# A change to a kernel

A Trainium2 kernel in Tile for eight cores. Each change is traced through the code before it is run; then its result is given, and at the end why.

## The inputs

From the reference program:

~~~python
D_MODEL = 1024
BATCH = 1
SEQ = 256
DEPTH = 1
MOBA_HEADS = 8
MOBA_HEAD_DIM = 64
MOBA_BLOCK = 256
MOBA_TOPK = 3
MOBA_Q_CHUNK = 64
DIFF_HEADS = 4
DIFF_HEAD_DIM = 64
ATTN_Q_BLOCK = 128
ROPE_THETA = 10000.0
N_GROUPS = 4
EXPERTS_PER_GROUP = 8
N_EXPERTS = N_GROUPS * EXPERTS_PER_GROUP
EXPERT_TOPK = 2
D_EXPERT = 512
NORM_EPS = 1e-6
NEG_INF = -1e30
MOBA_WIDTH = MOBA_HEADS * MOBA_HEAD_DIM
DIFF_QK_WIDTH = DIFF_HEADS * 2 * DIFF_HEAD_DIM
DIFF_V_WIDTH = DIFF_HEADS * 2 * DIFF_HEAD_DIM
_SEGMENTS = (MOBA_WIDTH, MOBA_WIDTH, MOBA_WIDTH, DIFF_QK_WIDTH, DIFF_QK_WIDTH, DIFF_V_WIDTH, D_MODEL, D_MODEL)
IN_WIDTH = sum(_SEGMENTS)
IN_SPLITS = tuple(int(s) for s in np.cumsum(_SEGMENTS)[:-1])
kernel_name = 'hybrid_moba_diffattn_hmoe_adaln'
_drawn_inputs = setup_float32
def setup_float32(seed: int = 0) -> dict:
    key = jax.random.key(0)
    ks = jax.random.split(key, 24)
    D = D_MODEL
    def nrm(k, shape, scale):
        return jax.random.normal(k, shape, jnp.float32) * scale
    return {
        'x': nrm(ks[0], (BATCH, SEQ, D), 1.0),
        'c': nrm(ks[1], (BATCH, D), 1.0),
        'w_ada': nrm(ks[2], (DEPTH, D, 6 * D), 0.5 * D ** -0.5),
        'b_ada': nrm(ks[3], (DEPTH, 6 * D), 0.02),
        'norm1_g': 1.0 + nrm(ks[4], (DEPTH, D), 0.02),
        'w_in': nrm(ks[5], (DEPTH, D, IN_WIDTH), D ** -0.5),
        'lambda_q1': nrm(ks[6], (DEPTH, DIFF_HEAD_DIM), 0.1),
        'lambda_k1': nrm(ks[7], (DEPTH, DIFF_HEAD_DIM), 0.1),
        'lambda_q2': nrm(ks[8], (DEPTH, DIFF_HEAD_DIM), 0.1),
        'lambda_k2': nrm(ks[9], (DEPTH, DIFF_HEAD_DIM), 0.1),
        'diff_subln_g': 1.0 + nrm(ks[10], (DEPTH, 2 * DIFF_HEAD_DIM), 0.02),
        'w_proj_moba': nrm(ks[11], (DEPTH, MOBA_WIDTH, D), MOBA_WIDTH ** -0.5),
        'w_proj_diff': nrm(ks[12], (DEPTH, DIFF_V_WIDTH, D), DIFF_V_WIDTH ** -0.5),
        'w_out': nrm(ks[13], (DEPTH, D, D), D ** -0.5),
        'norm2_g': 1.0 + nrm(ks[14], (DEPTH, D), 0.02),
        'w_group': nrm(ks[15], (DEPTH, D, N_GROUPS), D ** -0.5),
        'b_group': nrm(ks[16], (DEPTH, N_GROUPS), 0.01),
        'w_expert': nrm(ks[17], (DEPTH, D, N_EXPERTS), D ** -0.5),
        'b_expert': nrm(ks[18], (DEPTH, N_EXPERTS), 0.01),
        'w_gate': nrm(ks[19], (DEPTH, N_EXPERTS, D, D_EXPERT), D ** -0.5),
        'w_up': nrm(ks[20], (DEPTH, N_EXPERTS, D, D_EXPERT), D ** -0.5),
        'w_down': nrm(ks[21], (DEPTH, N_EXPERTS, D_EXPERT, D), D_EXPERT ** -0.5),
        'final_g': 1.0 + nrm(ks[22], (D,), 0.02),
    }
def setup_float32(seed=0):
    import zlib
    import numpy as np
    out = dict(_drawn_inputs(seed))
    spreads = {}
    factors = {'b_ada': 2.98,
     'norm1_g': 7.835,
     'lambda_q1': 64.0,
     'lambda_k1': 5.392,
     'lambda_q2': 4.232,
     'lambda_k2': 8.0,
     'diff_subln_g': 8.0,
     'norm2_g': 5.443,
     'b_group': 8.0,
     'b_expert': 8.0,
     'final_g': 8.065}
    for name, (base, spread) in spreads.items():
        noise = np.random.default_rng([zlib.crc32(name.encode()), seed]).standard_normal(out[name].shape)
        drawn = base * np.exp(spread * noise) if base else spread * noise
        out[name] = jnp.asarray(drawn.astype(out[name].dtype))
    for name, factor in factors.items():
        out[name] = (out[name] * factor).astype(out[name].dtype)
    return out
def setup_inputs():
    return {k: jnp.asarray(v).astype(jnp.bfloat16) for k, v in setup_float32(0).items()}
~~~

## The kernel

This version passes the check below.

~~~python
import numpy as np
from concourse import mybir, bass
from concourse.masks import make_identity, make_causal_mask, make_upper_triangular
AX = ("core_a", "core_b", "hbm")
GROUPS = [list(range(8))]
f32 = mybir.dt.float32
f16 = mybir.dt.float16
bf = mybir.dt.bfloat16
ALU = mybir.AluOpType
ACTF = mybir.ActivationFunctionType
XAX = mybir.AxisListType.X
def input_shard_spec():
    return {
        "w_ada": (None, AX, None),
        "c": (None, AX),
        "w_group": (None, AX, None),
        "w_expert": (None, AX, None),
        "w_gate": (None, AX, None, None),
        "w_up": (None, AX, None, None),
        "w_down": (None, AX, None, None),
    }
def bc(ap, axis, n):
    a = ap.unsqueeze(axis)
    shape = list(a.shape)
    shape[axis] = n
    return a.broadcast_to(shape)
def rope_consts():
    inv = 1.0 / (10000.0 ** (np.arange(0, 64, 2, dtype=np.float32) / 64))
    ang = np.arange(256, dtype=np.float32)[None, :] * inv[:, None].astype(np.float32)
    cos, sin = np.cos(ang), np.sin(ang)
    return np.stack([cos, sin], 1).astype(np.float32)
def kernel(tc, ins, outs):
    nc = tc.nc
    V, A, G, PE, SP = nc.vector, nc.scalar, nc.gpsimd, nc.tensor, nc.sync
    out = outs[0]
    def mm(o, l, r, s, e):
        return nc.tensor.matmul(o, l, r, start=s, stop=e)
    def exchange(pairs, **kw):
        with tc.collective(replica_groups=GROUPS, shared_outs=[d[:] for d, _ in pairs], sems=len(pairs)) as cc:
            incs = [cc.remote_dma_broadcast_einops(d[:], s[:], remote_sem=cc.sems[i], **kw) for i, (d, s) in enumerate(pairs)]
            return [cc.wait_inc(cc.sems[i], incs[i], acquire=[d[:]]) for i, (d, s) in enumerate(pairs)]
    with tc.sbuf_pool(name="sbo", bufs=1) as sbo, tc.sbuf_pool(name="sb", bufs=1) as sb, tc.psum_pool(name="ps", bufs=1) as ps:
        _n = [0]
        KB = 1024
        CAP, TOP = 64, 256
        place = {
            "wp": 0, "xg": 0, "ysp0": 4 * KB,  "ysp4": 6 * KB, "ysp6": 7 * KB, "yrp0": 8 * KB, "yrp4": 10 * KB, "yrp6": 11 * KB, "hid": 12 * KB, "fs": 14 * KB,
            "wo": 16 * KB, "ye0": 16 * KB, "ye1": 18 * KB, "sg": 20 * KB, "fo0": 24 * KB, "fo1": 26 * KB, "Sg": 28 * KB, "Sw": 29 * KB, "SwT": 30 * KB, "fgb": 31 * KB,
            "hh": 32 * KB, "hl": 36 * KB, "mg": 32 * KB, "x2": 34 * KB, "h2": 35 * KB, "h2h": 36 * KB, "hs0": 37 * KB, "hs1": 38 * KB,
            "ada": 40 * KB, "weu3": 40 * KB, "H0": 48 * KB, "H1": 50 * KB,
            "xs": 53 * KB, "hf": 16 * KB, "weg3": 53 * KB,
            "wi": 61 * KB, "wed3": 61 * KB,
        }
        def T(shape, dt, name):
            _n[0] += 1
            if name in place:
                return sbo.tile(shape, dt, name=f"{name}_{_n[0]}", tag=f"{name}_{_n[0]}", offset=place[name])
            return sb.tile(shape, dt, name=f"{name}_{_n[0]}", tag=f"{name}_{_n[0]}")
        def P(tag, shape, dt=f32):
            _n[0] += 1
            return ps.tile(shape, dt, name=f"p{tag}_{_n[0]}", tag=tag)
        def after(x, *ys):
            for y in ys:
                tc.add_manual_dep(x.ins, y.ins.name, mybir.DependencyInfo(mybir.DependencyClass.NoSync, mybir.DependencyReason.DATA), reason="order")
        pid = SP.partition_id()
        vpid = V.partition_id()
        tab = A.preload_act_table_set("natural_log_exp_and_others")
        eps = T([128, 1], f32, "eps")
        V.memset(eps[:], 1e-6)
        def rsqrt(o, i, scale):
            A.activation(o, i, ACTF.Ln, scale=scale, bias=eps[:])
            A.activation(o, o, ACTF.Exp, scale=-0.5)
        chain = []
        def load(o, i, back=None):
            d = SP.dma_start(out=o, in_=i)
            if back:
                if chain:
                    after(d, chain[-1])
                if len(chain) >= back:
                    tc.add_manual_dep(d.ins, chain[-back].ins.name, mybir.DependencyInfo(mybir.DependencyClass.Sync, mybir.DependencyReason.DATA), reason="pace")
                chain.append(d)
            return d
        win = ins["w_in"]
        crow = T([1, 128], bf, "crow")
        ada = T([128, 6144], bf, "ada")
        d0 = load(ada[:, 0:1024], ins["w_ada"][0, :, 0:1024])
        d1 = load(crow[:], ins["c"][:, :])
        d2 = load(ada[:, 1024:2048], ins["w_ada"][0, :, 1024:2048])
        after(d1, d0)
        after(d2, d1)
        xt = T([128, 2, 1024], bf, "xt")
        d4 = load(xt[:, 0, :], ins["x"][0, 0:128, :])
        d3 = load(xt[:, 1, :], ins["x"][0, 128:256, :])
        after(d3, d4)
        vra = T([24, 128], bf, "vra")
        after(d4, d2)
        ropes = T([32, 2, 256], f32, "ropes")
        wi = T([128, 8, 6, 64], bf, "wi")
        for i, j0, j1 in ((0, 0, 8), (1, 0, 8), (2, 0, 8)):
            rows = win[0, 128 * j0:128 * j1, :].rearrange("(k p) c -> p k c", p=128)
            dw = load(wi[:, j0:j1, 2 * i:2 * i + 2, :].rearrange("p k a c -> p k (a c)"), rows[:, :, bass.ds(pid * 128 + (pid // 4) * 1024 + 512 * i, 128)])
            after(dw, d3)
            d3 = dw
            if i + j0 == 0:
                for o, src in ((ropes[:], nc.inline_tensor(rope_consts(), name="rope_tab")[:, :, :]), (vra[0:16, :], ins["b_ada"][0, 0:2048].rearrange("(r p) -> r p", p=128)), (vra[16:24, :], ins["norm1_g"][0].rearrange("(r p) -> r p", p=128))):
                    dw = load(o, src)
                    after(dw, d3)
                    d3 = dw
        load(ada[:, 2048:4096], ins["w_ada"][0, :, 2048:4096], 3)
        vrb = T([57, 128], bf, "vrb")
        load(vrb[0:32, :], ins["b_ada"][0, 2048:6144].rearrange("(r p) -> r p", p=128))
        load(ada[:, 4096:6144], ins["w_ada"][0, :, 4096:6144], 3)
        load(vrb[32:40, :], ins["norm2_g"][0].rearrange("(r p) -> r p", p=128))
        load(vrb[40:41, :], ins["diff_subln_g"][:, :])
        wgt = T([128, 8, 256], bf, "wgt")
        load(wgt[:], win[0, :, bass.ds(pid * 256 + 3072, 256)].rearrange("(k p) c -> p k c", p=128), 3)
        lams = T([1, 4, 64], bf, "lams")
        rb = T([1, 36], bf, "rb")
        wrl = T([128, 36], bf, "wrl")
        fgr = T([8, 128], bf, "fgr")
        small = [(wrl[:, 0:4], ins["w_group"][0]), (wrl[:, 4:36], ins["w_expert"][0])]
        small += [(lams[:, i, :], ins[n][:, :]) for i, n in enumerate(("lambda_q1", "lambda_k1", "lambda_q2", "lambda_k2"))]
        small += [(rb[:, 0:4], ins["b_group"][:, :]), (rb[:, 4:36], ins["b_expert"][:, :])]
        small += [(fgr[:], ins["final_g"][:].rearrange("(r p) -> r p", p=128))]
        wp = T([128, 8, 1024], bf, "wp")
        for h in range(8):
            n = ("w_proj_moba", "w_proj_diff")[h // 4]
            load(wp[:, h, :], ins[n][0, 128 * (h % 4):128 * (h % 4) + 128], 4)
            load(*small[h])
        weg, weu, wed = [], [], []
        def load_gu(e):
            weg.append(T([128, 8, 512], bf, f"weg{e}"))
            weu.append(T([128, 8, 512], bf, f"weu{e}"))
            for w, n in ((weg, "w_gate"), (weu, "w_up")):
                for h in range(4):
                    load(w[e][:, 2 * h:2 * h + 2, :], ins[n][0, e, 256 * h:256 * h + 256].rearrange("(k p) c -> p k c", p=128), 4)
        dn = {0: [], 2: []}
        def load_down(e0):
            for e in (e0, e0 + 1):
                wed.append(T([128, 4, 1024], bf, f"wed{e}"))
            for h in range(2):
                for k in range(2):
                    for e in (e0, e0 + 1):
                        if e0 and h:
                            c = slice(512 + 256 * k, 768 + 256 * k)
                            for k0, k1 in (((0, 3), (3, 4)) if k and e == 3 else ((0, 4),)):
                                load(wed[e][:, k0:k1, c], ins["w_down"][0, e, 128 * k0:128 * k1, c].rearrange("(k p) c -> p k c", p=128), 4)
                        else:
                            dn[e0].append(load(wed[e][:, 2 * k:2 * k + 2, 512 * h:512 * h + 512], ins["w_down"][0, e, 256 * k:256 * k + 256, 512 * h:512 * h + 512].rearrange("(k p) c -> p k c", p=128), 4))
        ident = T([128, 128], f32, "ident")
        make_identity(nc, ident[:])
        identb = T([128, 128], bf, "identb")
        G.tensor_copy(identb[:], ident[:])
        ones = T([128, 128], f32, "ones")
        V.memset(ones[:], 1.0)
        onesb = T([128, 1], bf, "onesb")
        V.memset(onesb[:], 1.0)
        cmask = T([128, 384], bf, "cmask")
        V.memset(cmask[:], 0.0)
        make_causal_mask(nc, cmask[:, 0:128], mask_val=-1e30)
        V.tensor_copy(cmask[:, 256:384], cmask[:, 0:128])
        identh = T([128, 128], f16, "identh")
        V.tensor_copy(identh[:], ident[:])
        ustr = T([128, 128], bf, "ustr")
        make_upper_triangular(nc, ustr[:], val=1.0, diag=False)
        uinc = T([128, 128], bf, "uinc")
        make_upper_triangular(nc, uinc[:], val=1.0, diag=True)
        iota_i = T([128, 64], mybir.dt.int32, "iota_i")
        G.iota(iota_i[:], pattern=[[1, 64]], base=1, channel_multiplier=0)
        zerob = T([128, 512], bf, "zerob")
        zm = V.memset(zerob[:], 0.0)
        shift = T([128, 512], bf, "shift")
        V.memset(shift[:], 0.0)
        pwm = P("d", [128, 512])
        for i in range(18):
            w0 = mm(pwm[:, 0:128], zerob[:, 0:128], zerob[:, 0:128], True, True)
        pcc = P("a", [128, 1], bf)
        after(nc.tensor.transpose(pcc[:], crow[:], identb[0:1, 0:1]), w0)
        cc_ = T([128, 1], f32, "cc_")
        V.tensor_copy(cc_[:], pcc[:])
        cc_ = cc_[:]
        ce = T([128, 1], f32, "ce")
        cexp = A.activation(ce[:], cc_, ACTF.Exp, scale=-1.0)
        V.tensor_scalar(ce[:], ce[:], 1.0, None, ALU.add)
        V.reciprocal(ce[:], ce[:])
        V.tensor_tensor(ce[:], ce[:], cc_, ALU.mult)
        chl = T([128, 2], f16, "chl")
        V.tensor_copy(chl[:, 0:1], ce[:])
        chl_done = V.tensor_tensor(chl[:, 1:2], ce[:], chl[:, 0:1], ALU.subtract)
        early, late = [], []
        iota = T([128, 64], f32, "iota")
        qsum = T([128, 4, 32], f32, "qsum")
        early.append(V.tensor_reduce(qsum[:, 0, :], ident[:].rearrange("p (i t) -> p t i", i=4), XAX, ALU.add))
        for i in range(1, 4):
            early.append(V.tensor_copy(qsum[:, i, :], qsum[:, 0, :]))
        rsg = T([32, 4, 32], f32, "rsg")
        early.append(V.tensor_copy(rsg[:, 1::2, :], qsum[0:32, 1::2, :]))
        early.append(V.tensor_scalar(rsg[:, 0::2, :], qsum[0:32, 0::2, :], -1.0, None, ALU.mult))
        perm = T([128, 128], f32, "perm")
        pv, iv = (t_[:].rearrange("p (h a c) -> p h a c", h=2, a=2) for t_ in (perm, ident))
        late.append(V.tensor_copy(pv[:, :, 0, :], iv[:, :, 1, :]))
        late.append(V.tensor_copy(pv[:, :, 1, :], iv[:, :, 0, :]))
        late.append(V.tensor_copy(iota[:], iota_i[:]))
        fsel = T([8, 2, 4, 32], bf, "fsel")
        for h in range(2):
            late.append(V.tensor_copy(fsel[:, h], bc(identb[0:8, 4 * h:4 * h + 4], 2, 32)))
        late.append(V.tensor_copy(shift[:, 256:384], identb[:]))
        for d in early:
            after(d, chl_done)
        def warm(n, *prev):
            w = None
            for i in range(n):
                w2 = mm(pwm[:, 0:128], identb[:], identb[:], True, True)
                if w is None and prev:
                    after(w2, *prev)
                w = w2
            return w
        w1 = warm(14)
        def mods_part(c0, n, tag, extra=()):
            pm = P(tag, [128, n, 2])
            for j in range(n):
                last = mm(pm[:, j, :], ada[:, 128 * (c0 + j):128 * (c0 + j) + 128], chl[:], True, True)
            s = T([128, n], f32, "mods")
            red = V.tensor_reduce(s[:], pm[:], XAX, ALU.add)
            g = T([128, 8, n], f32, "modg")
            got = exchange([(g, s), *extra], repeat="R P F -> S P R F")
            return g, last, red, got[0]
        def mods_sum(g, n, bias, prev=None):
            m = T([128, n], f32, "modm")
            mred = V.tensor_reduce(m[:], g[:].rearrange("p r c -> p c r"), XAX, ALU.add)
            if prev is not None:
                after(mred, prev)
            V.tensor_tensor(m[:], m[:], bias, ALU.add)
            return m
        mg1, ml1, mr1, got1 = mods_part(0, 16, "b")
        w2 = warm(24, ml1)
        pva = P("c", [128, 24], bf)
        pvt = nc.tensor.transpose(pva[:], vra[:], identb[0:24, 0:24])
        after(pvt, w2)
        w2 = warm(5, pvt)
        prope = P("a", [128, 2, 256])
        for i, m in enumerate((qsum[0:32], rsg[:])):
            rm = mm(prope[:, i, :], m.rearrange("p i t -> p (i t)"), ropes[:, i, :], True, True)
            after(rm, w2)
            w2 = rm
        rope = T([128, 2, 256], f32, "rope")
        vca = T([128, 24], f32, "vca")
        vcopy = V.tensor_copy(vca[:], pva[:])
        ssq = T([128, 3], f32, "ssq")
        xs = T([128, 2, 1024], f32, "xs")
        xsT = [P(t, [128, 2, 256]) for t in "efgh"]
        sq0 = A.activation(xs[:, 0, :], xt[:, 0, :], ACTF.Square, accum_out=ssq[:, 0:1])
        after(sq0, cexp)
        xsq = V.scalar_tensor_tensor(xs[:, 1, 0:640], xt[:, 1, 0:640], 1.0, xt[:, 1, 0:640], ALU.mult, ALU.mult, accum_out=ssq[:, 1:2])
        after(A.activation(xs[:, 1, 640:1024], xt[:, 1, 640:1024], ACTF.Square, accum_out=ssq[:, 2:3]), sq0)
        after(xsq, mr1)
        ssum = V.tensor_tensor(ssq[:, 1:2], ssq[:, 1:2], ssq[:, 2:3], ALU.add)
        after(vcopy, ssum)
        r1 = T([128, 2], f32, "r1")
        rsqrt(r1[:], ssq[:, 0:2], 1.0 / 1024)
        for c0, c1 in ((0, 384), (384, 768)):
            xs0 = A.activation(xs[:, 0, c0:c1], xt[:, 0, c0:c1], ACTF.Copy, scale=r1[:, 0:1])
        xsc = vcopy
        for a, c0, c1 in ((1, 0, 512), (1, 512, 1024), (0, 768, 1024)):
            x_ = V.tensor_scalar(xs[:, a, c0:c1], xt[:, a, c0:c1], r1[:, a:a + 1], None, ALU.mult)
            after(x_, xsc)
            xsc = x_
        after(A.copy(rope[:], prope[:]), xs0)
        for j in range(8):
            for a in range(2):
                xtr = nc.tensor.transpose(xsT[j // 2][:, j % 2, 128 * a:128 * a + 128], xs[:, a, 128 * j:128 * j + 128], ident[:])
                if j == 0:
                    after(xtr, w2)
        m1 = mods_sum(mg1, 16, vca[:, 0:16], xsc)
        sh1 = m1[:, 0:8]
        A1 = T([128, 8], f32, "A1")
        a1i = V.scalar_tensor_tensor(A1[:], m1[:, 8:16], 1.0, vca[:, 16:24], ALU.add, ALU.mult)
        for d in late:
            after(d, a1i)
        hh = T([128, 8, 256], f16, "hh")
        hl = T([128, 8, 256], f16, "hl")
        hf = T([128, 8, 256], f32, "hf")
        QA, KA, V0, V1 = P("a", [128, 256]), P("b", [128, 256]), P("c", [128, 128]), P("d", [128, 128])
        for j in range(8):
            src = xsT[j // 2][:, j % 2, :]
            A.activation(hf[:, j, :], src, ACTF.Identity, bias=sh1[:, j:j + 1], scale=A1[:, j:j + 1])
            V.tensor_copy(hh[:, j, :], hf[:, j, :])
            (G if j in (1, 3, 5) else V).tensor_tensor(hl[:, j, :], hf[:, j, :], hh[:, j, :], ALU.subtract)
            for i, hx in enumerate((hh, hl)):
                s, e = (j == 0 and i == 0), (j == 7 and i == 1)
                mm(QA[:], wi[:, j, 0:2, :].rearrange("p a c -> p (a c)"), hx[:, j, :], s, e)
                qk = mm(KA[:], wi[:, j, 2:4, :].rearrange("p a c -> p (a c)"), hx[:, j, :], s, e)
        def values(js, prev):
            for j in js:
                wv = wi[:, j, 4:6, :].rearrange("p a c -> p (a c)")
                for i, hx in enumerate((hh, hl)):
                    s, e = (j == 0 and i == 0), (j == 7 and i == 1)
                    first = mm(V0[:], hx[:, j, 0:128], wv, s, e)
                    if j == js[0] and i == 0:
                        after(first, prev)
                    last = mm(V1[:], hx[:, j, 128:256], wv, s, e)
            return last
        wo = T([128, 8, 1024], bf, "wo")
        for h in range(8):
            load(wo[:, h, :], ins["w_out"][0, 128 * h:128 * h + 128], 4)
            if h + 8 < len(small):
                load(*small[h + 8])
        load_gu(0)
        load_gu(1)
        load_down(0)
        load_gu(2)
        pg = [None, None]
        def gates(j, ks, prev):
            for k in ks:
                for i, hx in enumerate((hh, hl)):
                    last = mm(pg[j][:], wgt[:, k, 128 * j:128 * j + 128], hx[:, k, :], k == 0 and i == 0, k == 7 and i == 1)
                    if k == ks[0] and i == 0:
                        after(last, prev)
            return last
        Q, K, Qs, Ks, tq, tk = [T([128, 256], f32, n) for n in ("Q", "K", "Qs", "Ks", "tq", "tk")]
        prot = P("g", [128, 2, 256])
        A.copy(Qs[:], QA[:])
        A.copy(Ks[:], KA[:])
        vl = values(range(0, 2), qk)
        after(mm(prot[:, 0, :], perm[:], Qs[:], True, True), vl)
        lastrot = mm(prot[:, 1, :], perm[:], Ks[:], True, True)
        V.tensor_tensor(Q[:], QA[:], rope[:, 0, :], ALU.mult)
        V.tensor_tensor(K[:], KA[:], rope[:, 0, :], ALU.mult)
        V.tensor_tensor(tq[:], prot[:, 0, :], rope[:, 1, :], ALU.mult)
        tkl = V.tensor_tensor(tk[:], prot[:, 1, :], rope[:, 1, :], ALU.mult)
        V.tensor_tensor(Q[:], Q[:], tq[:], ALU.add)
        V.tensor_tensor(K[:], K[:], tk[:], ALU.add)
        pvb = P("h", [128, 41], bf)
        after(nc.tensor.transpose(pvb[:], vrb[0:41, :], identb[0:41, 0:41]), lastrot)
        wrg = T([128, 8, 36], bf, "wrg")
        mg2, ml2, mr2, _ = mods_part(16, 32, "e", [(wrg, wrl)])
        after(mr2, tkl)
        vl = values(range(2, 4), ml2)
        oT = []
        S_ = [P("a", [128, 384]), P("b", [128, 384])]
        for h in range(2):
            after(mm(S_[h][:], identb[:], cmask[:], True, False), vl)
        for h in range(2):
            b0 = 64 * h
            S = S_[h]
            mm(S[:, 0:128], Q[b0:b0 + 64, 0:128], K[b0:b0 + 64, 0:128], False, False)
            smm = mm(S[:, 128:384], Q[b0:b0 + 64, 128:256], K[b0:b0 + 64, :], False, True)
        vl = values(range(4, 8), smm)
        vs = [T([128, 128], f32, "vs") for _ in range(2)]
        pg[0], pg[1] = P("e", [128, 256]), P("f", [128, 256])
        gl = gates(0, range(4), vl)
        PT_ = [P("c", [128, 384]), P("d", [128, 384])]
        prs, dgs = [], []
        for h in range(2):
            S = S_[h]
            mx = T([128, 2], f32, "mx")
            V.tensor_reduce(mx[:, 0:1], S[:, 0:128], XAX, ALU.max)
            V.tensor_reduce(mx[:, 1:2], S[:, 128:384], XAX, ALU.max)
            mxl = V.tensor_scalar(mx[:], mx[:], -0.125, None, ALU.mult)
            pr = T([128, 384], f32, "pr")
            sm = T([128, 2], f32, "sm")
            A.activation(pr[:, 0:128], S[:, 0:128], ACTF.Exp, bias=mx[:, 0:1], scale=0.125, accum_out=sm[:, 0:1])
            pre = A.activation(pr[:, 128:384], S[:, 128:384], ACTF.Exp, bias=mx[:, 1:2], scale=0.125, accum_out=sm[:, 1:2])
            prs.append((pr, sm, mxl, pre))
        vcb = T([128, 41], f32, "vcb")
        for a, v in ((0, V0), (1, V1)):
            cp = (A.copy, V.tensor_copy)[a]
            vsl_ = cp(vs[a][:], v[:])
            after(vsl_, (pre, mxl)[a])
        for h in range(2):
            pr, sm, _, _ = prs[h]
            after(V.reciprocal(sm[:], sm[:]), vsl_)
            dg = T([128, 2, 128], f32, "dg")
            for a in range(2):
                dgl = V.tensor_scalar(dg[:, a, :], ident[:], sm[:, a:a + 1], None, ALU.mult)
            PT = PT_[h]
            for i in range(3):
                ptm = mm(PT[:, 128 * i:128 * i + 128], pr[:, 128 * i:128 * i + 128], dg[:, min(i, 1), :], True, True)
                if h == 0 and i == 0:
                    after(ptm, gl)
        for h in range(2):
            PT = PT_[h]
            pt = T([128, 384], f32, "pt")
            ptl = (A.copy if h else V.tensor_copy)(pt[:], PT[:])
            if h == 0:
                after(ptl, dgl)
                after(V.tensor_copy(vcb[:], pvb[:]), ptl)
            O = P("ab"[h], [128, 256])
            om0 = mm(O[:, 0:128], vs[0][:], pt[:, 0:128], True, True)
            after(om0, ptm)
            mm(O[:, 128:256], vs[0][:], pt[:, 128:256], True, False)
            oml = mm(O[:, 128:256], vs[1][:], pt[:, 256:384], False, True)
            o = T([128, 8, 32], f32, "o")
            ocp = A.copy(o[:], O[:].rearrange("p (s t) -> p s t", s=8))
            oT.append(o)
        load_gu(3)
        load_down(2)
        lp = T([1, 2, 64], f32, "lp")
        after(V.tensor_tensor(lp[:], lams[:, 0::2, :], lams[:, 1::2, :], ALU.mult), ptl)
        l2 = T([1, 2], f32, "l2")
        V.tensor_reduce(l2[:], lp[:], XAX, ALU.add)
        A.activation(l2[:], l2[:], ACTF.Exp)
        nlam = T([1, 1], f32, "nlam")
        nl0 = V.tensor_tensor(nlam[:], l2[:, 1:2], l2[:, 0:1], ALU.subtract)
        V.tensor_scalar(nlam[:], nlam[:], -0.2, None, ALU.add)
        m2 = mods_sum(mg2, 32, vcb[:, 0:32], ptl)
        g1, sh2, sc2, g2 = [m2[:, 8 * i:8 * i + 8] for i in range(4)]
        A2 = T([128, 8], f32, "A2")
        V.scalar_tensor_tensor(A2[:], sc2, 1.0, vcb[:, 32:40], ALU.add, ALU.mult)
        wr = T([128, 8, 36], f32, "wr")
        wrc = V.tensor_copy(wr[:], wrg[:])
        after(wrc, ptl)
        rb32 = T([1, 36], f32, "rb32")
        after(V.tensor_copy(rb32[:], rb[:]), ptl)
        sh2b = T([128, 8, 32], f32, "sh2b")
        sh2l = V.tensor_copy(sh2b[:], bc(sh2, 2, 32))
        after(sh2l, wrc)
        biasr = T([32, 36], f32, "biasr")
        after(nl0, sh2l)
        gl = gates(0, range(4, 8), oml)
        pl = P("c", [128, 1])
        plm = mm(pl[:], ones[0:1, :], nlam[:], True, True)
        nl = T([128, 1], f32, "nl")
        V.tensor_copy(nl[:], pl[:])
        after(plm, gl)
        gates(1, range(8), plm)
        gs = T([128, 8, 2, 32], f32, "gs")
        for j in range(2):
            gs1 = A.activation(gs[:, :, j, :], pg[j][:].rearrange("p (s t) -> p s t", s=8), ACTF.Exp, scale=-1.0)
            after(V.tensor_scalar(gs[:, :, j, :], gs[:, :, j, :], 1e18, 1.0, ALU.min, ALU.add), sh2l)
            A.activation(gs[:, :, j, :], gs[:, :, j, :], ACTF.Ln)
            gsl = A.activation(gs[:, :, j, :], gs[:, :, j, :], ACTF.Exp, scale=-1.0)
        gr = T([128, 8, 2, 32], f32, "gr")
        om = T([128, 8, 32], f32, "om")
        od = T([128, 8, 32], f32, "od")
        with tc.collective(replica_groups=GROUPS, shared_outs=[om[:], od[:], gr[:]], sems=3) as cx:
            i0 = cx.remote_dma_broadcast_einops(om[:], oT[0][:], remote_sem=cx.sems[0], rearrange="R P S F -> S P R F")
            i1 = cx.remote_dma_broadcast_einops(od[:], oT[1][:], remote_sem=cx.sems[1], rearrange="R P S F -> S P R F")
            cx.wait_inc(cx.sems[0], i0, acquire=[om[:]])
            cx.wait_inc(cx.sems[1], i1, acquire=[od[:]])
            i2 = cx.remote_dma_broadcast_einops(gr[:], gs[:], remote_sem=cx.sems[2], rearrange="R P S J F -> S P R J F")
            cx.wait_inc(cx.sems[2], i2, acquire=[gr[:]])
        sub8 = T([128, 1], f32, "sub8")
        after(V.tensor_scalar(sub8[:], vcb[:, 40:41], 0.8, None, ALU.mult), ptl)
        zero = T([128, 128], f16, "zero")
        G.memset(zero[:], 0.0)
        sel = T([128, 2, 32], bf, "sel")
        for a in range(2):
            after(V.tensor_copy(sel[:, a, :], shift[:, bass.ds(vpid * 32 + (256 - 128 * a), 32)]), sh2l)
        pxo = P("g", [128, 8, 32])
        for j in range(8):
            for a in range(2):
                after(mm(pxo[:, j, :], xt[:, a, 128 * j:128 * j + 128], sel[:, a, :], a == 0, a == 1), gl)
        xT = T([128, 8, 32], f32, "xT")
        xTc = A.copy(xT[:], pxo[:])
        hi = T([128, 8, 32], f16, "hi")
        lo = T([128, 8, 32], f16, "lo")
        for b, ob in ((0, om), (64, od)):
            src = ob[b:b + 64, 0:4, :]
            hic = A.copy(hi[b:b + 64, 0:4, :], src)
            after(gs1, hic)
            lom = V.tensor_tensor(lo[b:b + 64, 0:4, :], src, hi[b:b + 64, 0:4, :], ALU.subtract)
        dd = T([128, 4, 32], f32, "dd")
        V.scalar_tensor_tensor(dd[:], od[:, 4:8, :], nl[:], om[:, 4:8, :], ALU.mult, ALU.add)
        sq = T([128, 4, 32], f32, "sq")
        V.tensor_tensor(sq[:], dd[:], dd[:], ALU.mult)
        pq = P("b", [128, 128])
        mm(pq[:], ones[:], sq[:].rearrange("p a t -> p (a t)"), True, True)
        rs = T([128, 4, 32], f32, "rs")
        rsqrt(rs[:].rearrange("p a t -> p (a t)"), pq[:], 1.0 / 128)
        V.scalar_tensor_tensor(dd[:], dd[:], sub8[:], rs[:], ALU.mult, ALU.mult)
        hid_ = A.copy(hi[:, 4:8, :], dd[:])
        after(xTc, hid_)
        V.tensor_tensor(lo[:, 4:8, :], dd[:], hi[:, 4:8, :], ALU.subtract)
        pp = [P("d", [128, 2, 4, 32]), P("c", [128, 2, 4, 32])]
        for br in range(2):
            for h in range(2):
                for c in range(4):
                    cb = 4 * h + c
                    for k in range(4):
                        for i, hx in enumerate((hi, lo)):
                            mm(pp[h][:, br, c, :], wp[:, 4 * br + k, 128 * cb:128 * cb + 128], hx[:, 4 * br + k, :], k == 0 and i == 0, k == 3 and i == 1)
        grv = gr[:].rearrange("p r j t -> p (r j) t").rearrange("p (b c) t -> p b c t", b=2)
        mg = T([128, 2, 8, 32], f32, "mg")
        mh = T([128, 8, 32], f16, "mh")
        ml = T([128, 8, 32], f16, "ml")
        for h in range(2):
            c = slice(4 * h, 4 * h + 4)
            for br in range(2):
                V.tensor_tensor(mg[:, br, c, :], pp[h][:, br], grv[:, br, c, :], ALU.mult)
            V.tensor_tensor(mg[:, 0, c, :], mg[:, 0, c, :], mg[:, 1, c, :], ALU.add)
            A.copy(mh[:, c, :], mg[:, 0, c, :])
            V.tensor_tensor(ml[:, c, :], mg[:, 0, c, :], mh[:, c, :], ALU.subtract)
        pz = [P("a", [128, 4, 32]), P("b", [128, 4, 32])]
        for zh in range(2):
            mm(pz[zh][:].rearrange("p c t -> p (c t)"), zero[:], identh[:], True, False)
        for kh in range(2):
            for zh in range(2):
                for c in range(4):
                    cb = 4 * zh + c
                    for k in range(4 * kh, 4 * kh + 4):
                        for i, hx in enumerate((mh, ml)):
                            pzl = mm(pz[zh][:, c, :], wo[:, k, 128 * cb:128 * cb + 128], hx[:, k, :], False, kh == 1 and c == 3 and k == 7 and i == 1)
        pbias = P("h", [32, 36])
        pbl = mm(pbias[:], ones[0:1, 0:32], rb32[:], True, False)
        after(pbl, pzl)
        for j in range(8):
            pbl = mm(pbias[:], sh2b[:, j, :], wr[:, j, :], False, j == 7)
        x2 = T([128, 8, 32], f32, "x2")
        XA = T([128, 8, 32], f32, "XA")
        XAh = T([128, 8, 32], f16, "h2h")
        s2 = T([128, 8, 32], f32, "s2")
        p2 = P("d", [32, 1])
        pr_ = P("c", [32, 36])
        for zh in range(2):
            c = slice(4 * zh, 4 * zh + 4)
            V.tensor_tensor(x2[:, c], pz[zh][:], bc(g1[:, c], 2, 32), ALU.mult)
            V.tensor_tensor(x2[:, c], x2[:, c], xT[:, c], ALU.add)
            A.activation(s2[:, c], x2[:, c], ACTF.Square)
            xal = V.tensor_tensor(XA[:, c], x2[:, c], bc(A2[:, c], 2, 32), ALU.mult)
            A.copy(XAh[:, c], XA[:, c])
            for j in range(4 * zh, 4 * zh + 4):
                prm = mm(pr_[:], XA[:, j, :], wr[:, j, :], j == 0, j == 7)
                if j == 0:
                    after(prm, pbl)
            for j in range(4 * zh, 4 * zh + 4):
                lastp2 = mm(p2[:], s2[:, j, :], ones[:, 0:1], j == 0, j == 7)
        after(V.tensor_copy(biasr[:], pbias[:]), xal)
        r2 = T([32, 1], f32, "r2")
        A.activation(r2[:], p2[:], ACTF.Ln, scale=1.0 / 1024, bias=eps[0:32])
        A.activation(r2[:], r2[:], ACTF.Exp, scale=-0.5)
        pn = P("e", [32, 1024], f16)
        for j in range(8):
            lastpn = nc.tensor.transpose(pn[:, 128 * j:128 * j + 128], XAh[:, j, :], identh[:])
            if j == 0:
                after(lastpn, lastp2)
        px2 = P("f", [128, 2, 128])
        for h in range(2):
            wx = mm(px2[:, h, :], x2[:, 4 * h:4 * h + 4, :].rearrange("p c t -> p (c t)"), ident[:], True, True)
            after(wx, lastpn)
        x2n = T([128, 2, 128], f32, "x2n")
        pfg = P("h", [128, 2, 128])
        for h in range(2):
            fgm = mm(pfg[:, h, :], fsel[:, h].rearrange("r c t -> r (c t)"), fgr[:], True, True)
            after(fgm, wx)
        pwm3 = P("d", [128, 512])
        for i in range(44):
            after(mm(pwm3[:, 0:128], identb[:], identb[:], True, True), fgm)
        fgb = T([128, 2, 128], f32, "fgb")
        hs = [T([32, 512], f16, f"hs{i}") for i in range(2)]
        ws = T([32, 32], f16, "ws")
        lg = T([32, 36], f32, "lg")
        V.scalar_tensor_tensor(lg[:], pr_[:], r2[:], biasr[:], ALU.mult, ALU.add)
        ngm = T([32, 1], f32, "ngm")
        V.tensor_reduce(ngm[:], lg[:, 0:4], XAX, ALU.max, negate=True)
        gx = T([32, 4], f32, "gx")
        gsum = T([32, 1], f32, "gsum")
        A.activation(gx[:], lg[:, 0:4], ACTF.Exp, bias=ngm[:], accum_out=gsum[:])
        pen = T([32, 4], f32, "pen")
        V.tensor_scalar(pen[:], lg[:, 0:4], ngm[:], 0.0, ALU.add, ALU.is_lt)
        em = T([32, 32], f32, "em")
        V.scalar_tensor_tensor(em[:].rearrange("t (g e) -> t g e", g=4), bc(pen[:], 2, 8), -1e30, lg[:, 4:36].rearrange("t (g e) -> t g e", g=4), ALU.mult, ALU.add)
        m8 = T([32, 8], f32, "m8")
        V.max(m8[:], em[:])
        nm1 = T([32, 1], f32, "nm1")
        V.tensor_scalar(nm1[:], m8[:, 0:1], -1.0, None, ALU.mult)
        A.activation(hs[0][:], pn[:, 0:512], ACTF.Copy, scale=r2[:])
        ex = T([32, 32], f32, "ex")
        exi = A.activation(ex[:], em[:], ACTF.Exp, bias=nm1[:])
        after(A.activation(hs[1][:], pn[:, 512:1024], ACTF.Copy, scale=r2[:]), exi)
        esum = T([32, 1], f32, "esum")
        V.scalar_tensor_tensor(ex[:], em[:], m8[:, 1:2], ex[:], ALU.is_ge, ALU.mult, accum_out=esum[:])
        V.tensor_tensor(esum[:], esum[:], gsum[:], ALU.mult)
        V.reciprocal(esum[:], esum[:])
        wsl = V.tensor_scalar(ws[:], ex[:], esum[:], None, ALU.mult)
        after(V.tensor_copy(fgb[:], pfg[:]), wsl)
        tc.add_manual_dep(dn[0][6].ins, wsl.ins.name, mybir.DependencyInfo(mybir.DependencyClass.Sync, mybir.DependencyReason.DATA), reason="queue")
        after(A.copy(x2n[:], px2[:]), exi)
        H = [T([128, 2, 512], f16, f"H{i}") for i in range(2)]
        Wa = T([128, 2, 32], f16, "Wa")
        exchange([(H[0], hs[0]), (Wa, ws), (H[1], hs[1])], repeat="R t f -> S (R t) f", strict_dest=False)
        mk = T([128, 2, 4], bf, "mk")
        wsel = Wa[:, :, bass.ds(vpid * 4, 4)]
        V.tensor_scalar(mk[:], wsel, 0.0, None, ALU.is_gt)
        pc = P("g", [128, 2, 4])
        mm(pc[:, 0, :], ustr[:], mk[:, 0, :], True, False)
        mm(pc[:, 0, :], ustr[:], mk[:, 1, :], False, True)
        mm(pc[:, 1, :], uinc[:], mk[:, 0, :], True, False)
        mm(pc[:, 1, :], ustr[:], mk[:, 1, :], False, True)
        ps1 = T([128, 2, 4], f32, "ps1")
        V.scalar_tensor_tensor(ps1[:], pc[:], 1.0, mk[:], ALU.add, ALU.mult)
        Sg = T([128, 2, 4, 64], f16, "Sg")
        for a in range(2):
            sgl = V.tensor_tensor(Sg[:, a], bc(iota[:], 1, 4), bc(ps1[:, a, :], 2, 64), ALU.is_equal)
        Wm = T([128, 2, 4], f32, "Wm")
        after(V.tensor_copy(Wm[:], wsel), sgl)
        xg = T([128, 8, 256], bf, "xg")
        def gather():
            for i, blocks in enumerate(((0, 1), (2, 3), (4, 5), (6,), (7,))):
                px = P("cdabc"[i], [128, 2, 256])
                for b in blocks:
                    for a in range(2):
                        mm(px[:, b - blocks[0], :], H[b // 4][:, a, 128 * (b % 4):128 * (b % 4) + 128], Sg[:, a].rearrange("p e c -> p (e c)"), a == 0, a == 1)
                if i % 2:
                    for b in blocks:
                        A.activation(xg[:, b, :], px[:, b - blocks[0], :], ACTF.Identity, bias=sh2[:, b:b + 1])
                else:
                    n = len(blocks)
                    V.tensor_tensor(xg[:, blocks[0]:blocks[0] + n, :], px[:, 0:n, :], bc(sh2[:, blocks[0]:blocks[0] + n], 2, 256), ALU.add)
        def spread(dst):
            for pr2 in range(2):
                pw = P("cd"[pr2], [128, 2, 128], bf)
                for a in range(2):
                    nc.tensor.transpose(pw[:, a, :], Sw[:, a, 2 * pr2:2 * pr2 + 2, :].rearrange("p e c -> p (e c)"), identb[:])
                A.copy(dst[:, pr2, :].rearrange("q (p a) -> q a p", a=2), pw[:])
        gather()
        Sw = T([128, 2, 4, 64], bf, "Sw")
        G.tensor_tensor(Sw[:], Sg[:], bc(Wm[:], 3, 64), ALU.mult)
        SwT = T([128, 2, 256], bf, "SwT")
        spread(SwT)
        ye = [T([128, 1024], bf, f"ye{i}") for i in range(2)]
        hid = T([128, 4, 4, 64], bf, "hid")
        sg = T([128, 4, 4, 64], f32, "sg")
        yT = [P(t, [128, 2, 256]) for t in "efgh"]
        parts = [(0, 4), (4, 6), (6, 8)]
        ys = [T([128, b1 - b0, 8, 32], bf, f"ysp{b0}") for b0, b1 in parts]
        yr = [T([128, 8, b1 - b0, 32], bf, f"yrp{b0}") for b0, b1 in parts]
        for z in range(4):
            mm(yT[z][:].rearrange("p j t -> p (j t)"), zerob[:, 0:128], zerob[:], True, False)
        def gate_up(e, hid, main=True):
            pgu = P("ab"[e % 2], [128, 2, 4, 64])
            for w, i in ((weg, 0), (weu, 1)):
                for f in range(4):
                    for k in range(8):
                        last = mm(pgu[:, i, f, :], w[e][:, k, 128 * f:128 * f + 128], xg[:, k, 64 * e:64 * e + 64], k == 0, k == 7)
            if main:
                silu = A.activation(sg[:, e], pgu[:, 0], ACTF.Silu)
            else:
                silu = A.activation(sg[:, e], pgu[:, 0], ACTF.Exp, scale=-1.0)
                V.tensor_scalar(sg[:, e], sg[:, e], 1.0, None, ALU.add)
                V.reciprocal(sg[:, e], sg[:, e])
                V.tensor_tensor(sg[:, e], sg[:, e], pgu[:, 0], ALU.mult)
            hm = V.tensor_tensor(hid[:, e], sg[:, e], pgu[:, 1], ALU.mult)
            return last, silu, hm
        def down(pr2, c0, c1, tag, hid, prev=None):
            py = P(tag, [128, c1 - c0])
            e = 2 * pr2
            for k in range(4):
                for q in range(2):
                    last = nc.tensor.matmul(py[64 * q:64 * q + 64, :], hid[:, e + q, k, :], wed[e + q][:, k, c0:c1], start=k == 0, stop=k == 3, tile_position=(0, 64 * q))
                    if prev is not None:
                        after(last, prev)
                        prev = last
            (V.tensor_copy if tag == "c" else A.copy)(ye[pr2][:, c0:c1], py[:])
            return last
        def down_last(prev):
            py = [P(t, [128, 128]) for t in "ac"]
            for q, ks in ((0, (0, 1, 2, 3)), (1, (0, 1, 2)), (1, (3,))):
                for n in range(2):
                    for k in ks:
                        last = nc.tensor.matmul(py[n][64 * q:64 * q + 64, :], hid[:, 2 + q, k, :], wed[2 + q][:, k, 768 + 128 * n:896 + 128 * n], start=k == 0, stop=k == 3, tile_position=(0, 64 * q))
                        after(last, prev)
                        prev = last
            V.tensor_copy(ye[1][:, 768:896], py[0][:])
            A.copy(ye[1][:, 896:1024], py[1][:])
            return last
        def combine(pr2, b0, b1, prev, SwT, main=True):
            for j in range(b0, b1):
                last = mm(yT[j // 2][:, j % 2, :], ye[pr2][:, 128 * j:128 * j + 128], SwT[:, pr2, :], False, bool(main and pr2 == 1 and j in ((1, 3, 4, 6) if main == 1 else (1, 3, 5, 7))))
                after(last, prev)
                prev = last
            return last
        gate_up(0, hid)
        gl, _, _ = gate_up(1, hid)
        dl = down(0, 0, 512, "c", hid, gl)
        down(0, 512, 1024, "d", hid, dl)
        g2l, _, _ = gate_up(2, hid)
        combine(0, 0, 5, combine(0, 6, 7, g2l, SwT), SwT)
        gl, silu, h3 = gate_up(3, hid)
        after(A.preload_act_table_set("natural_log_exp_and_others"), silu)
        mka = T([128, 2, 32], bf, "mka")
        after(V.tensor_scalar(mka[:], Wa[:], 0.0, None, ALU.is_gt), h3)
        ptot = P("a", [1, 32])
        for a in range(2):
            after(mm(ptot[:], onesb[:], mka[:, a, :], a == 0, a == 1), gl)
        most = T([1, 1], mybir.dt.int32, "most")
        V.tensor_reduce(most[:], ptot[:], XAX, ALU.max)
        dl = down(1, 0, 512, "c", hid)
        y7 = P("b", [128, 256])
        y7a = mm(y7[:], ye[0][:, 896:1024], SwT[:, 0, :], True, False)
        after(y7a, dl)
        dl = combine(1, 0, 4, y7a, SwT)
        dl = down(1, 512, 768, "d", hid, dl)
        y5 = P("d", [128, 256])
        dl = down_last(dl)
        dl = combine(1, 4, 5, dl, SwT)
        y5a = mm(y5[:], ye[0][:, 640:768], SwT[:, 0, :], True, False)
        after(y5a, dl)
        dl = y5a
        y5l = mm(y5[:], ye[1][:, 640:768], SwT[:, 1, :], False, True)
        after(y5l, dl)
        dl = combine(1, 6, 7, y5l, SwT)
        lastc = mm(y7[:], ye[1][:, 896:1024], SwT[:, 1, :], False, True)
        after(lastc, dl)
        ssq3 = T([128, 2], f32, "ssq3")
        junk = T([128, 128], f32, "junk")
        rg = T([128, 2, 1], f32, "rg")
        r3 = T([128, 1], f32, "r3")
        fs = [T([128, 128], bf, "fsa"), T([128, 128], bf, "fsb")]
        fo = [T([128, 2, 512], bf, f"fo{i}") for i in range(2)]
        def tail(lastc, y5, y7, keep=False):
            for p, (b0, b1) in enumerate(parts):
                for z in range(b0 // 2, b1 // 2):
                    if z > 1:
                        V.tensor_scalar(ys[p][:, 0], yT[z][:, 0, :].rearrange("p (s t) -> p s t", s=8), g2[:, 2 * z:2 * z + 1], None, ALU.mult)
                        A.activation(ys[p][:, 1], (y5, y7)[z - 2].rearrange("p (s t) -> p s t", s=8), ACTF.Copy, scale=g2[:, 2 * z + 1:2 * z + 2])
                    else:
                        V.tensor_tensor(ys[p][:, 2 * z - b0:2 * z - b0 + 2].rearrange("p j s t -> p j (s t)"), yT[z][:], bc(g2[:, 2 * z:2 * z + 2], 2, 256), ALU.mult)
            with tc.collective(replica_groups=GROUPS, shared_outs=[y[:] for y in yr] + [f[:] for f in fo] + [rg[:]], sems=6) as cy:
                inc = [cy.remote_dma_broadcast_einops(yr[i][:], ys[i][:], remote_sem=cy.sems[i], rearrange="R P J S F -> S P R J F") for i in range(3)]
                for i in range(3):
                    cy.wait_inc(cy.sems[i], inc[i], acquire=[yr[i][:]])
                pf = [P("a", [128, 128]), P("c", [128, 128])]
                for half in range(2):
                    pfl = mm(pf[half][:], ident[:], x2n[:, half, :], True, False)
                    after(pfl, lastc)
                for r in range(8):
                    pfl = mm(pf[0][:], yr[0][:, r].rearrange("p j t -> p (j t)"), identb[:], False, r == 7)
                for p in (1, 2):
                    for r in range(8):
                        hp = slice(64 * p - 64, 64 * p)
                        nc.tensor.matmul(pf[1][hp, :], yr[p][:, r].rearrange("p j t -> p (j t)"), identb[:], start=False, stop=r == 7, tile_position=(0, 64 * p - 64))
                p3 = P("b", [128, 1])
                tot = [0] * 2
                for half in range(2):
                    A.activation(junk[:], pf[half][:], ACTF.Square, accum_out=ssq3[:, half:half + 1])
                    mm(p3[:], qsum[:].rearrange("p i t -> p (i t)"), ssq3[:, half:half + 1], half == 0, half == 1)
                    fsl = V.tensor_tensor(fs[half][:], pf[half][:], fgb[:, half, :], ALU.mult)
                    for c in range(4):
                        i = half
                        if half and c == 3:
                            rsqrt(r3[:], p3[:], 1.0 / 1024)
                            rinc = cy.remote_dma_broadcast_einops(rg[:], r3[0:32, :], remote_sem=cy.sems[5], repeat="R t f -> S (R t) f", strict_dest=False)
                        tot[i] += cy.remote_dma_broadcast_einops(fo[i][:, :, 128 * c:128 * c + 128], fs[half][32 * c:32 * c + 32, :], remote_sem=cy.sems[3 + i], repeat="R t f -> S (R t) f", strict_dest=False)
                cy.wait_inc(cy.sems[5], rinc, acquire=[rg[:]])
                for i in range(2):
                    cy.wait_inc(cy.sems[3 + i], tot[i], acquire=[fo[i][:]])
            for i in range(2):
                for a, c0, c1 in ((1, 256, 512), (0, 0, 512), (1, 0, 256)):
                    f, sc = fo[i][:, a, c0:c1], rg[:, a, :]
                    if c0 and not i:
                        A.activation(f, f, ACTF.Copy, scale=sc)
                    else:
                        V.tensor_scalar(f, f, sc, None, ALU.mult)
                SP.dma_start(out=out[0].rearrange("(p a) d -> p a d", a=2)[:, :, 512 * i:512 * i + 512], in_=fo[i][:])
            if keep:
                for half in range(2):
                    after(V.tensor_copy(x2n[:, half, :], pf[half][:]), fsl)
        tail(lastc, y5[:], y7[:], True)
        cnt = nc.values_load(most[0:1, 0:1], min_val=0, max_val=256)
        psr = T([128, 2, 4], f32, "psr")
        with tc.If(cnt > CAP):
            for z in range(4):
                mm(yT[z][:].rearrange("p j t -> p (j t)"), zerob[:, 0:128], zerob[:], True, False)
            V.tensor_copy(psr[:], ps1[:])
            for r in range(CAP, TOP, CAP):
                V.tensor_scalar(psr[:], psr[:], -float(CAP), None, ALU.add)
                for a in range(2):
                    V.tensor_tensor(Sg[:, a], bc(iota[:], 1, 4), bc(psr[:, a, :], 2, 64), ALU.is_equal)
                gather()
                V.tensor_tensor(Sw[:], Sg[:], bc(Wm[:], 3, 64), ALU.mult)
                spread(SwT)
                for e in range(4):
                    gate_up(e, hid, False)
                for pr2 in range(2):
                    down(pr2, 0, 512, "c", hid)
                    dl = down(pr2, 512, 1024, "d", hid)
                    lastc = combine(pr2, 0, 8, dl, SwT, 2 * (r + CAP == TOP))
            tail(lastc, yT[2][:, 1, :], yT[3][:, 1, :])
~~~

## The check

Each version is built for the chip and then run in the instruction-level simulator with its race detector on. The run must end, and the outputs must be finite and agree with the reference within bounds. A version can fail by a data race, a semaphore race, a deadlock, NaN or inf, wrong values, a read of memory that it has not written, or a refusal by the build. The simulator fills memory that was never written with NaN and refuses most reads of bytes that still belong to an earlier tile. Tile gives a tile its slot at its first write; tiles of one tag take their slots in the order in which the code first writes them, while other ready work may be reordered; a deadlock over slots is found when the kernel is built.

## Change 1, to the kernel above

~~~diff
--- before.py
+++ after.py
@@ -655,10 +655,10 @@
             return last
         def down_last(prev):
             py = [P(t, [128, 128]) for t in "ac"]
-            for q, ks in ((0, (0, 1, 2, 3)), (1, (0, 1, 2)), (1, (3,))):
+            for q, ks in ((0, (0, 1, 2, 3)), (1, (0, 1, 2))):
                 for n in range(2):
                     for k in ks:
-                        last = nc.tensor.matmul(py[n][64 * q:64 * q + 64, :], hid[:, 2 + q, k, :], wed[2 + q][:, k, 768 + 128 * n:896 + 128 * n], start=k == 0, stop=k == 3, tile_position=(0, 64 * q))
+                        last = nc.tensor.matmul(py[n][64 * q:64 * q + 64, :], hid[:, 2 + q, k, :], wed[2 + q][:, k, 768 + 128 * n:896 + 128 * n], start=k == 0, stop=k == ks[-1], tile_position=(0, 64 * q))
                         after(last, prev)
                         prev = last
             V.tensor_copy(ye[1][:, 768:896], py[0][:])
@@ -686,10 +686,20 @@
         most = T([1, 1], mybir.dt.int32, "most")
         V.tensor_reduce(most[:], ptot[:], XAX, ALU.max)
         dl = down(1, 0, 512, "c", hid)
+        pht = P("a", [128, 128], bf)
+        ht = nc.tensor.transpose(pht[:], hid[:, 2:4, 3, :], identb[:])
+        after(ht, dl)
+        hT = T([128, 128], bf, "hT")
+        A.copy(hT[64:128, :], pht[64:128, :])
         y7 = P("b", [128, 256])
         y7a = mm(y7[:], ye[0][:, 896:1024], SwT[:, 0, :], True, False)
-        after(y7a, dl)
-        dl = combine(1, 0, 4, y7a, SwT)
+        after(y7a, ht)
+        pht2 = P("d", [128, 256])
+        zl = mm(pht2[:], hT[64:128, :], SwT[64:128, 1, :], True, True)
+        after(zl, y7a)
+        hz = T([128, 256], bf, "hz")
+        A.copy(hz[:], pht2[:])
+        dl = combine(1, 0, 4, zl, SwT)
         dl = down(1, 512, 768, "d", hid, dl)
         y5 = P("d", [128, 256])
         dl = down_last(dl)
@@ -699,6 +709,10 @@
         dl = y5a
         y5l = mm(y5[:], ye[1][:, 640:768], SwT[:, 1, :], False, True)
         after(y5l, dl)
+        for j in (6, 7):
+            dz = mm(yT[3][:, 0, :] if j == 6 else y7[:], wed[3][:, 3, 128 * j:128 * j + 128], hz[:], False, False)
+            after(dz, y5l)
+            y5l = dz
         dl = combine(1, 6, 7, y5l, SwT)
         lastc = mm(y7[:], ye[1][:, 896:1024], SwT[:, 1, :], False, True)
         after(lastc, dl)
~~~

### Trace

1. The hunks, in order.
- `down_last`: the third entry `(1, (3,))` is removed and the stop flag becomes `k == ks[-1]`. This touches tags "a" and "c", `hid` and `wed[2..3]`.
- After `down(1, 0, 512, "c", hid)`: new PSUM tile `pht` (tag "a", bf, 256 B), SBUF tile `hT` [128,128] bf, PSUM tile `pht2` (tag "d", 1 KiB) and SBUF tile `hz` [128,256] bf. There is one transpose, one matmul and two ScalarE copies. `y7a` and `combine(1, 0, 4, ...)` get new predecessors.
- After `y5l`: two matmuls `dz`, into `yT[3][:, 0, :]` and `y7`.

2. What does `down_last` now leave out? For q=0, ks is (0,1,2,3): start at k=0, stop at k=3. For q=1, ks is (0,1,2): start at 0, stop at 2. Both n=0 (columns 768–895) and n=1 (896–1023) run. Rows 64–127 of `ye[1][:, 768:1024]` therefore lack expert 3's slice k=3. That is a missing term in output blocks j=6 and j=7 only, because 768 = 128·6. Every element of `py` is still written, by both column tiles, so the two copies read only written bytes.

3. Is the missing term restored algebraically? It is the sum over slots c and features f of `wed[3][f,3,col] · hid[f,3,3,c] · SwT[64+c,1,tok]`.
- `hid[:, 2:4, 3, :]` has free sizes 2 and 64, so the transpose gives row 64·q + c. Rows 64–127 are expert 3, q=1, its 64 slots.
- `hT[64:128]` is [c, f]. `zl` uses it as stationary operand with `SwT[64:128, 1, :]` moving, giving hz[f, tok], 128 by 256.
- In `spread`, the transpose of `Sw[:, a, 2*pr2:2*pr2+2, :]` puts expert 2·pr2+q at rows 64q; for pr2=1, rows 64–127 are expert 3. The two operands match.
- `dz` uses `wed[3][:, 3, 128*j:128*j+128]` as [f, col] against `hz`, giving [col, tok]. j=6 goes to `yT[3][:, 0, :]`, which is `yT[j // 2][:, j % 2]`; j=7 goes to `y7`, where the main pass keeps block 7.

The term returns exactly once in each block. Token order is that of `SwT`'s columns, as in `combine`.

4. Are the new operands legal?
- The transpose output is bf, like its input, and goes to PSUM. It has 128 unit-step elements, an even count starting on a bank, so the pairwise 4-byte writing of narrow transposes that the Trainium skill's PSUM page describes puts every element at its own address.
- Its input keeps two free dims (step 256 count 2, step 1 count 64), which do not merge. Elsewhere the kernel hands PE flattened operands. Could this be refused? The SBUF page describes an operand as a start address with step/count pairs in a 4-D layout, and dim 0 here is the plain partition dim, so the hardware form exists. The shape check inside the builder's `transpose` is not printed; this remains the one open point.
- `hT[64:128]` and `SwT[64:128, ...]` both start at partition 64 with K=64, the shape already used by `Q[b0:b0 + 64, ...]` at b0=64. The default row position follows the operands' start.
- ScalarE reads bf and fp32 from PSUM and writes bf to SBUF, which has no 4-byte write rule.

5. Is anything read unwritten? `hT[0:64]` is never written, but the only reader is `hT[64:128, :]`. `pht` is fully written and its upper half read. `pht2` gets start=True over 256 columns before `hz` copies all 256. Slice `wed[3][:, 3, 768:1024]` is written by the last piece of `load_down(2)`: h=1, k=1, e=3, rows (3,4), columns 768–1023. `dz` reads exactly that, and Tile makes it wait for the load.

6. Do PSUM slots circulate? Each tag has one bank.
- "a": `gate_up(2)`, then `ptot`, then `pht`, then `py[0]`. `pht` needs the `most` reduction to finish reading `ptot`; that depends on `mka`, after `h3`, and on matmuls after `gl`. None waits on `pht`. `py[0]` needs the `hT` copy done, which needs only `ht`.
- "d": `down(0, 512, 1024)`, then `pht2`, then `down(1, 512, 768, "d")`, then `y5`. The down pass follows `combine`, which follows `zl`; its slot waits for the `hz` copy, which needs only `zl`.
- "b": `gate_up(3)`, then `y7`, unchanged apart from the edge to `ht`.

Manual edges run dl, ht, y7a, zl, combine, down, down_last, combine(4), y5a, y5l, dz6, dz7, combine(6), lastc. Each points backward in program order, and no cycle forms.

7. Do the accumulation bits survive? The narrow transpose clears bits in bank "a", where `ptot` is already consumed. `zl` starts only in bank "d". `y7a` starts bank "b" before `dz7`, and nothing else with start touches "b" until `lastc`. `yT[3]` was opened by the zero matmul over all 512 columns, so `dz6` adds. Both `dz` have stop False and precede the stopping matmuls: `combine(1, 6, 7, y5l, SwT)`, where `y5l` is rebound to the last `dz`, and `lastc` after it. The readers in `tail` follow those.

8. Row-tile conflict on `zl`? Its row tile is partitions 64–127 into bank "d". The next matmuls go to the `yT` banks, and the next writer of "d" waits for the `hz` copy. No differing row tiles meet in one bank.

9. Space: `hT` and `hz` add 768 B. The overlaid region ends at 69 KiB (61 + 8). The unplaced tiles sum to roughly 132 KiB, the nine expert weight tiles being 72 KiB of it. About 201.2 KiB plus 0.75 stays some 6 KiB below 208.

10. The overflow branch: its `down(pr2, 512, 1024, "d", hid)` runs all four k for both experts, and `combine(pr2, 0, 8, ...)` covers j=6 and 7. It does not use `down_last`, so nothing is lost or counted twice. `SwT` and `hid` are rewritten there after `zl` and `ht` read them, as tracked tile accesses.

11. Rounding: `hz` is rounded to bf16 after an fp32 sum, where before the term was rounded within `ye`. For one token at most one slot of expert 3 is nonzero, so this is one bf16 rounding of hid times weight, of the same size as those already present. Routing is computed earlier and is untouched.

12. Forecast: no race, slot cycle or missing term was found. The riskiest new access is the unflattened `hid[:, 2:4, 3, :]` into the transpose; the 4-D operand form supports it, while an unseen builder shape check is the leftover risk. On values, the closing line is `dz = mm(yT[3][:, 0, :] if j == 6 else y7[:], ...)`, placed before the stopping matmuls. A pass is expected.

Verdict before the run: it passes the check (chance of passing: 77 in 100).

### Result

The version was refused by the build.

~~~text
AssertionError: matmul: the stationary operand (lhsT) lowers to [[1024, 128], [256, 2], [1, 64]], which must be a [K, M] pattern with exactly one free dimension (got 3 dims including the partition dim); slice or rearrange lhsT so its free dims merge (the compiler back end: "RHS AP can only have one free dimension")
~~~

## Trying a fix

The build refuses the stationary operand of `ht`. In `hid`, shaped [128, 4, 4, 64], one partition holds 1024 elements and one expert 256. `hid[:, 2:4, 3, :]` therefore has two free dimensions, [256, 2] and [1, 64], which cannot merge because 256 is not 64. Step 4 left this shape check open; the change's `transpose` line trips it. A repair has to supply a stationary operand with one free dimension and still put expert 3's slots on partitions 64 to 127, where `SwT[64:128, 1, :]` holds them. `hid[:, 3, 3, :]` times `identb` into `pht[64:128, :]` does so, in the operand form of `down`'s q = 1 matmul. Expert 2's half was never read. The other new stationary operands have one free dimension.

~~~diff
--- before.py
+++ after.py
@@ -687,6 +687,6 @@
         V.tensor_reduce(most[:], ptot[:], XAX, ALU.max)
         dl = down(1, 0, 512, "c", hid)
-        pht = P("a", [128, 128], bf)
-        ht = nc.tensor.transpose(pht[:], hid[:, 2:4, 3, :], identb[:])
+        pht = P("a", [128, 128])
+        ht = nc.tensor.matmul(pht[64:128, :], hid[:, 3, 3, :], identb[:], start=True, stop=True, tile_position=(0, 64))
         after(ht, dl)
         hT = T([128, 128], bf, "hT")
~~~

The operand is now [1024, 128] by [1, 64], one free dimension. Multiplying by the identity gives each bf16 value exactly in fp32, and the copy into `hT` loses nothing. Rows 64 to 127 are written and only they are read. `pht` grows to 512 bytes per partition, still one bank, and no edge moves. The leftover risk is a fault that the refusal hid, in `zl`'s 64-row operands, the `dz` accumulation or the SBUF total; none shows in the code. Chance of passing: 87 in 100.

The patched version passed the check.

The run confirms that the operand with one free dimension is accepted and that the whole change then agrees with the reference; the patched version was not run on a chip. The patch cures the fault and adds no ordering. It gives up only the transposition of expert 2's half, which was not read. No other printed place needs mending. The new pieces ran together, so none of them is tested alone.

## Why change 1 failed

The rule comes from the build's message: outside `perf_mode=DoubleRow`, which this kernel does not use, a stationary operand may have exactly one free dimension once its dims are lowered. A transpose computes `in.T @ identity`, so its data is the stationary operand and falls under this rule. Two free dims with extents above 1 merge only where the outer step equals the inner extent times the inner step. Before the change, the printed slices of `hid` that went to the PE fixed both expert and k, as in `hid[:, 2 + q, k, :]`, and so kept a single free dim.

On a chip. The build refuses this version, so no program exists and nothing reaches a chip.

The trace in hindsight. Step 4 went wrong. It derived that the operand "keeps two free dims (step 256 count 2, step 1 count 64), which do not merge", asked whether that could be refused, and let it through because "the hardware form exists", leaving the builder's shape check as an open point. A general 4-D layout for operands does not settle what the build accepts as a stationary operand. Step 12 repeated the argument: "the 4-D operand form supports it".

The printed code pointed the other way. `spread` flattens its stationary operand, `Sw[:, a, 2*pr2:2*pr2+2, :].rearrange("p e c -> p (e c)")`, where the step 64 equals the extent 64 and the dims do merge. The new slice fixes k between two kept dims and cannot be flattened so. Step 4 noticed the habit without asking why it held.

Step 9's 201.2 KiB rests on a total of roughly 132 KiB for the unplaced tiles that is not itemised beyond the 72 KiB of expert weights. The patched version keeps `hT` and `hz` at the same size and passed, so space was not a fault. Steps 2, 3 and 6 agree with that pass.

To carry over. When a change adds a matmul or transpose, write out the lowered pattern of the stationary operand (for a transpose, the data) and check that its free dims merge into one. A slice that fixes a middle index between two kept dims, such as `hid[:, 2:4, 3, :]`, does not merge when the fixed dim and both kept dims have extents above 1.
